# A change to a kernel

A Trainium2 kernel in raw Bass. Each change is traced through the code before it is run; then its result is given, and at the end why.

## The inputs

From the reference program:

~~~python
D_MODEL = 1024
BATCH = 1
SEQ = 1024
DEPTH = 2
DEC_BATCH = 8
DEC_SEQ = 16
PAST_LEN = 512
CHUNK = 64
Q_BLOCK = 128
N_A = DEPTH // 2
N_B = DEPTH - N_A
M_HEADS = 4
M_DK = D_MODEL // (2 * M_HEADS)
M_DV = D_MODEL // M_HEADS
M_QK = M_HEADS * M_DK
M_V = M_HEADS * M_DV
M_PROJ = 2 * M_QK + M_V + D_MODEL + 2 * M_HEADS
DA_HEADS = 8
DA_DH = D_MODEL // (2 * DA_HEADS)
DA_Q = DA_HEADS * 2 * DA_DH
FFN_HIDDEN = -(-8 * D_MODEL // (3 * 256)) * 256
N_BUCKETS = 32
MAX_DISTANCE = 128
EPS = 1e-6
kernel_name = 'yoco_mlstm_diffattn_stream_step'
_drawn_inputs = setup_inputs
def setup_inputs(seed: int = 0) -> dict:
    key = jax.random.key(seed)
    ks = jax.random.split(key, 32)
    nrm = lambda k, shape, s=1.0: jax.random.normal(k, shape, jnp.float32) * s
    D = D_MODEL
    b_gate = jnp.concatenate([nrm(ks[10], (N_A, M_HEADS), 0.1),
                              3.0 + 3.0 * jax.random.uniform(ks[11], (N_A, M_HEADS), jnp.float32)], axis=-1)
    return {
        'x_prompt': nrm(ks[0], (BATCH, SEQ, D)),
        'x_sample': nrm(ks[1], (DEC_BATCH, DEC_SEQ, D)),
        'state_C': nrm(ks[2], (N_A, DEC_BATCH, M_HEADS, M_DV, M_DK), 0.5),
        'state_n': nrm(ks[3], (N_A, DEC_BATCH, M_HEADS, M_DK)),
        'state_m': nrm(ks[4], (N_A, DEC_BATCH, M_HEADS)),
        'cache_k': nrm(ks[5], (DEC_BATCH, PAST_LEN, DA_HEADS, 2, DA_DH)),
        'cache_v': nrm(ks[6], (DEC_BATCH, PAST_LEN, DA_HEADS, 2 * DA_DH)),
        'norm_g': 1.0 + nrm(ks[7], (DEPTH, 4, D), 0.02),
        'mlstm_w_in': nrm(ks[8], (N_A, D, M_PROJ), D ** -0.5),
        'mlstm_b_gate': b_gate,
        'mlstm_g_head': 1.0 + nrm(ks[12], (N_A, M_HEADS, M_DV), 0.02),
        'mlstm_w_out': nrm(ks[13], (N_A, M_V, D), M_V ** -0.5),
        'kv_g': 1.0 + nrm(ks[14], (D,), 0.02),
        'kv_w': nrm(ks[15], (D, 2 * DA_Q), D ** -0.5),
        'rel_bias': nrm(ks[16], (N_BUCKETS, DA_HEADS), 0.5),
        'diff_w_q': nrm(ks[17], (N_B, D, DA_Q), D ** -0.5),
        'diff_lam_q1': nrm(ks[18], (N_B, DA_DH), 0.1),
        'diff_lam_k1': nrm(ks[19], (N_B, DA_DH), 0.1),
        'diff_lam_q2': nrm(ks[20], (N_B, DA_DH), 0.1),
        'diff_lam_k2': nrm(ks[21], (N_B, DA_DH), 0.1),
        'diff_g_head': 1.0 + nrm(ks[22], (N_B, 2 * DA_DH), 0.02),
        'diff_w_o': nrm(ks[23], (N_B, DA_Q, D), DA_Q ** -0.5),
        'ffn_w_in': nrm(ks[24], (DEPTH, D, 2 * FFN_HIDDEN), D ** -0.5),
        'ffn_w_out': nrm(ks[25], (DEPTH, FFN_HIDDEN, D), FFN_HIDDEN ** -0.5),
    }
def setup_inputs(seed=0):
    import zlib
    import numpy as np
    out = dict(_drawn_inputs(seed))
    spreads = {}
    factors = {'kv_g': 2.873, 'diff_g_head': 6.0}
    for name, (base, spread) in spreads.items():
        noise = np.random.default_rng([zlib.crc32(name.encode()), seed]).standard_normal(out[name].shape)
        drawn = base * np.exp(spread * noise) if base else spread * noise
        out[name] = __import__('jax').numpy.asarray(drawn.astype(out[name].dtype))
    for name, factor in factors.items():
        out[name] = (out[name] * factor).astype(out[name].dtype)
    return out
~~~

## The kernel

This version passes the check below. Parts that the changes do not touch are left out, as marked.

~~~python
from contextlib import ExitStack
import math
import numpy as np
import concourse.bass as bass
from concourse import mybir
F32 = mybir.dt.float32
F32R = mybir.dt.float32r
ALU = mybir.AluOpType
ACT = mybir.ActivationFunctionType
AX_X = mybir.AxisListType.X
P = 128
D = 1024
SEQ = 1024
NB = 8
SL = 16
PAST = 512
T = SEQ + NB * SL
NT = T // P
KT = D // P
TC = 384
NC = T // TC
MH = 4
DK = 128
DV = 256
DH = 8
FF = 2816
FG = FF // 256
NBUCK = 32
EPS = 1e-6
LAM_INIT = 0.8 - 0.6 * math.exp(-0.3 * 1)
BIG = 1e30
NEAR = 256
TBL = 384
CONSTS = 9 * 16
C_ID, C_ONE, C_MP, C_MS = 0, 128, 256, 384
C_SELH = 512
C_SELL = C_SELH + MH * P
C_BM = C_SELL + NB
# ... lines 39 to 45 stand in the diff
    c[:, C_ONE:C_ONE + P] = 1.0
    s, t = np.meshgrid(np.arange(P), np.arange(P), indexing="ij")
    c[:, C_MP:C_MP + P] = np.where(s > t, BIG, 0.0)
    c[:, C_MS:C_MS + P] = np.where((s > t) | (s // SL != t // SL), BIG, 0.0)
    for h in range(MH):
        c[h, C_SELH + h * P:C_SELH + (h + 1) * P] = 1.0
    for b in range(NB):
        c[b * SL + SL - 1, C_SELL + b] = 1.0
        c[b * SL:(b + 1) * SL, C_BM + b] = 1.0
    row = np.arange(P) // SL % 2
    c[:, C_SJ] = row == 0
# ... lines 57 to 62 stand in the diff
    r[:, 0:SEQ:P] = 0.0
    r[:, SEQ::SL] = 0.0
    return r
def bucket_onehot():
    rel = np.arange(TBL) - (NEAR - 1)
    half = NBUCK // 2
    exact = half // 2
    n = np.abs(rel)
    large = exact + (np.log(np.maximum(n, 1).astype(np.float32) / np.float32(exact))
                     / np.float32(math.log(128 / exact)) * np.float32(half - exact)).astype(np.int32)
    bucket = np.where(rel > 0, half, 0) + np.where(n < exact, n, np.minimum(large, half - 1))
    return (np.arange(NBUCK)[:, None] == bucket[None, :]).astype(np.float32)
UNITS = {"gates": 1, "q_m": 4, "k_m": 4, "v_m": 8, "o_m": 8, "out_m": 8, "ffn0": 6 * FG,
         "q_a": 8, "k_a": 8, "v_a": 8, "out_a": 8, "ffn1": 6 * FG}
GROUPS = {"norm_in": 1, "gates": 1, "q_m": 4, "k_m": 4, "v_m": 8, "o_m": 8, "out_m": 8,
          "post0": 1, "pre0": 1, "ffn0": 12 * FG, "post1": 1, "pre1": 1, "q_a": 8, "k_a": 8, "v_a": 8,
          "out_a": 8, "post2": 1, "pre2": 1, "ffn1": 12 * FG, "post3": 1}
def starts(sizes):
    at, out = 0, {}
    for name, n in sizes.items():
        out[name] = at
        at += n
    out["end"] = at
    return out
U0 = starts(UNITS)
G0 = starts(GROUPS)
SPLITS = ["in", "out_m", "ffn0", "q_a", "kv_a", "out_a", "ffn1"]
POSTS = ["post0", "post1", "post2", "post3"]
NORMS = ["norm_in", "post0", "pre0", "post1", "pre1", "post2", "pre2", "post3"]
def squares_ready(name, k):
    return KT * (NORMS.index(name) - 1) + k + 1
def squares_used(name, k):
    return (KT - 1) * (NORMS.index(name) - 1) + k + 1
def build(nc, x_prompt, x_sample, state_C, state_n, state_m, cache_k, cache_v, norm_g, mlstm_w_in,
          mlstm_b_gate, mlstm_g_head, mlstm_w_out, kv_g, kv_w, rel_bias, diff_w_q, lam_q1, lam_k1,
          lam_q2, lam_k2, diff_g_head, diff_w_o, ffn_w_in, ffn_w_out, consts, resets, onehot,
          y_prompt, y_sample, p_C, p_n, p_m, p_k, p_v, s_C, s_n, s_m, s_k, s_v):
    ctx = ExitStack()
    with ctx, nc.allow_non_contiguous_dma(reason="a few gates, stabilisers and tables of rows"):
        def sem(name):
            return ctx.enter_context(nc.semaphore(name))
        base = -(-nc.sbuf_base // 32) * 32
        FB = KT * T * 4
        def at(name, off, shape, dt=F32):
            return nc.alloc_sbuf_tensor_at(name, shape, dt, offset=off)
        class Region:
            def __init__(self, lo, hi):
                self.at, self.hi = lo, hi
            def __call__(self, name, shape, dt=F32):
                n = 4 * int(np.prod(shape[1:]))
# ... lines 113 to 117 left out
        F1 = at("F1", base + FB, [P, KT, T])
# ... lines 119 to 125 left out
        CST = keep("CST", [P, C_N])
# ... lines 127 to 186 left out
        QM = r("QM", [P, NB, P])
        C0T = [r(f"C0T{i}", [P, 2, DV]) for i in range(2)]
        KWB = [QM[:, 2 * i:2 * i + 2, :] for i in range(2)]
        r = Region(XB, XB + 2 * FB)
        vp_at = r.at
        VP = r("VP", [P, SEQ // P, D])
        KC = [r(f"KC{i}", [P, 4, 4, P]) for i in range(2)]
        VC = [r(f"VC{i}", [P, 4, 4, P]) for i in range(2)]
        r2 = Region(vp_at, vp_at + 4 * SEQ * D // P)
        KC += [r2(f"KC{i}", [P, 4, 4, P]) for i in range(2, 4)]
        VC += [r2(f"VC{i}", [P, 4, 4, P]) for i in range(2, 4)]
        r2 = Region(r.at, r.at + 4 * DH * NEAR)
        BIAS = r("BIAS", [P, DH, NEAR])
        VNW = [r2(f"VNW{i}", [SL, 4, P]) for i in range(4)]
        r = Region(W[0] + 8192, W[1])
        NSA = r("NSA", [P, NT, P])
        RAWB = r("RAWB", [P, DH, NEAR])
        r = Region(*W)
        ST = r("ST", [P, 24, DH])
        FAR = r("FAR", [P, DH])
        BS = r("BS", [P, 2, 144])
        FARS = r("FARS", [P, 2])
        LAM = r("LAM", [P, 8])
        LQ = r("LQ", [P, 4, 64])
        NEG = r("NEG", [P, 1])
        RL0 = r("RL0", [P, 4])
        SSQ = r("SSQ", [P, 2, DH])
        MSQ = r("MSQ", [P, DH])
        RSTD = r("RSTD", [P, 2, DH])
        JNK = LQ[:, 0:2, :].rearrange("p a b -> p (a b)")
        A = (r.at, nc.sbuf_usable_end)
        r = Region(*A)
        PR = [r(f"PR{j}", [P, SEQ]) for j in range(2)]
        PR2 = [r(f"PRB{j}", [P, SEQ]) for j in range(2)]
        PTS = r("PTS", [P, SEQ // P, P])
        KNAT = r("KNAT", [P, 512])
        r = Region(*A)
        QZ = r("QZ", [P, NB, DH, 32])
        KTS = r("KTS", [P, 4, PAST])
# ... lines 226 to 232 stand in the diff
        OH = r("OH", [NBUCK, TBL])
        RB = r("RB", [NBUCK, DH])
        TBS = r("TBS", [DH, TBL])
        PS = ctx.enter_context(nc.psum_tensor("PS", [P, 8, 512], F32))
        def G(o):
            s = o % 2
            return PS[:, 3 * s:3 * s + 3, 0:TC]
        XS = nc.dram_tensor("xs_scratch", [P, KT, T], F32, kind="Internal").ap()
        VS = nc.dram_tensor("v_scratch", [T, D], F32, kind="Internal").ap()
        TB = nc.dram_tensor("bias_scratch", [DH, TBL], F32, kind="Internal").ap()
        ident = CST[:, C_ID:C_ID + P]
        ones = CST[:, C_ONE:C_ONE + P]
        xp = x_prompt.rearrange("b (t p) d -> p (b t) d", p=P)
        xs = x_sample.rearrange("b s d -> (b s) d")
        yp = y_prompt.rearrange("b (t p) d -> p (b t) d", p=P)
        ys = y_sample.rearrange("b s d -> (b s) d")
        kp = p_k.rearrange("b (t p) h j d -> p (b t) (h j d)", p=P)
        ks = s_k.rearrange("b s h j d -> (b s) (h j d)")
        vp = p_v.rearrange("b (t p) h e -> p (b t) (h e)", p=P)
        vs = s_v.rearrange("b s h e -> (b s) (h e)")
        vsc = VS.rearrange("(t p) d -> p t d", p=P)
        w_in = mlstm_w_in.rearrange("a (k p) m -> p (a k) m", p=P)
        w_out = mlstm_w_out.rearrange("a (k p) m -> p (a k) m", p=P)
        w_kv = kv_w.rearrange("(k p) m -> p k m", p=P)
        w_q = diff_w_q.rearrange("a (k p) m -> p (a k) m", p=P)
        w_o = diff_w_o.rearrange("a (k p) m -> p (a k) m", p=P)
        f_in = ffn_w_in.rearrange("l (k p) m -> p l k m", p=P)
        f_out = ffn_w_out.rearrange("l (g k p) m -> p l g k m", p=P, k=2)
        s_const = sem("s_const")
        g_ready = sem("g_ready")
        g_copied = sem("g_copied")
        s_zero = sem("s_zero")
        w_landed = [sem(f"w_landed{s}") for s in range(2)]
        w_split = sem("w_split")
        unit_free = sem("unit_free")
        group_ready = sem("group_ready")
        group_free = [sem(f"group_free{s}") for s in range(2)]
        x_hi = sem("x_hi")
        x_split = sem("x_split")
# ... lines 272 to 355 left out
        def mlstm_pe(pe):
# ... lines 357 to 360 left out
            for h in range(MH):
                sel = CST[0:MH, C_SELH + h * P:C_SELH + (h + 1) * P]
                pe.matmul(PS[:, B_N, 16 * h:16 * h + 8], sel, ROWS[0:MH, P - 1:SEQ:P], start=True, stop=True)
                mm = pe.matmul(PS[:, B_N, 16 * h + 8:16 * h + 16], sel, ROWS[0:MH, SEQ + SL - 1:T:SL], start=True, stop=True)
            mm.then_inc(l_tr, 1)
            pe.wait_ge(c_landed, 16)
            pe.transpose(PS[:, B_DEN, 0:NBH], N0R[:, :], CST[0:NBH, C_ID:C_ID + NBH]).then_inc(n_tr, 1)
            def q(h, i):
                return F1[:, h, tile(i)]
            def k(h, i):
                return F1[:, MH + h, tile(i)]
# ... lines 372 to 377 left out
            def scores(i):
                if i:
                    pe.wait_ge(l_ct, i)
                for h in range(MH):
                    mm = pe.matmul(PS[:, B_R, h * P:(h + 1) * P], CST[0:MH, C_SELH + h * P:C_SELH + (h + 1) * P],
# ... lines 383 to 468 left out
            pe.matmul(PS[0:NB, B_DEN, 0:MH], CST[:, C_SELL:C_SELL + NB], COL[:, CI:CI + MH], start=True, stop=True).then_inc(n_tr, 1)
# ... lines 470 to 562 left out
        def mlstm_dve(dve):
# ... lines 564 to 578 left out
            def maxima(i):
                dve.wait_ge(l_rbc, i + 1)
                mask = CST[:, C_MS:C_MS + P] if i == NSAM else CST[:, C_MP:C_MP + P]
                dve.tensor_tensor(RM[:, :, :], heads(PS[:, B_R, :]), rep(mask, MH), ALU.add).then_inc(l_rm, 1)
                dve.drain()
            def weights(i):
                dve.wait_ge(l_kn, i + 1)
                if i == NSAM:
                    for h in range(MH):
                        w = dve.tensor_scalar(WB[:, h, :], CST[:, C_BM:C_BM + NB], COL[:, CW + h:CW + h + 1], None, ALU.mult)
                    w.then_inc(l_wb, 1)
                else:
                    if i:
                        dve.wait_ge(l_cup, i)
                    for h in range(MH):
                        w = dve.tensor_scalar(KW[:, h, :], KN[:, h, :], COL[:, CW + h:CW + h + 1], None, ALU.mult)
# ... lines 595 to 599 left out
                dve.tensor_tensor(WT[:, :, :], heads(PS[:, B_S, :]), EE[:, :, :], ALU.mult).then_inc(l_wt, 1)
            def masked_queries():
                for h in range(MH):
                    if h:
                        dve.wait_ge(c_used, NB // 2 * h)
                    dst = bass.AP(QM[:, :, :].tensor, QM[:, :, :].offset, [list(QM[:, :, :].ap[0]), [P + SL, NB], [1, SL]])
                    dve.tensor_copy(dst, F1[:, h, SEQ:T].rearrange("p (b t) -> p b t", t=SL)).then_inc(l_qm, 1)
            def quotients(i):
                dve.wait_ge(l_inter, i + 1)
                dve.wait_ge(l_num, i + 1)
                if i == NSAM:
                    dve.tensor_tensor(QN[:, :, :], PS[:, B_DEN, 16:16 + NBH].rearrange("p (h b) -> p h b", h=MH),
                                      rep(CST[:, C_BM:C_BM + NB], MH), ALU.mult)
                    dve.drain()
                    dve.tensor_reduce(DEN[:, 1, :], QN[:, :, :], AX_X, ALU.add)
                    dve.drain()
                    dve.tensor_tensor(DEN[:, 0, :], DEN[:, 1, :], COL[:, CI:CI + MH], ALU.mult)
                else:
                    dve.tensor_tensor(DEN[:, 0, :], PS[:, B_DEN, 4:8], COL[:, CI:CI + MH], ALU.mult)
                dve.drain()
                dve.tensor_tensor(DEN[:, 1, :], PS[:, B_DEN, 0:4], DEN[:, 0, :], ALU.add)
                dve.drain()
                dve.tensor_scalar(DEN[:, 2, :], DEN[:, 1, :], -1.0, None, ALU.mult)
# ... lines 623 to 631 left out
                for j in range(2):
                    dve.tensor_tensor(HN[:, 2 * j:2 * j + 2, :], PS[:, B_NUM + j, :].rearrange("p (h v) -> p h v", h=2),
                                      ISB[:, 2 * j:2 * j + 2, :], ALU.add)
                dve.drain().then_inc(l_hn, 1)
            def new_state(i):
                dve.wait_ge(l_cup, i + 1)
                for h in range(MH):
                    dve.scalar_tensor_tensor(CT[:, h, :], CT[:, h, :], WS[:, h, i:i + 1],
                                             PS[:, 2 + h // 2, (h % 2) * DV:(h % 2 + 1) * DV], ALU.mult, ALU.add)
                dve.tensor_tensor(CTN[:, :], CTN[:, :], WS[:, :, i], ALU.mult)
                dve.drain()
                dve.tensor_tensor(CTN[:, :], CTN[:, :], PS[:, B_N, 0:MH], ALU.add).then_inc(l_ct, 1)
            def factors(i):
                dve.wait_ge(l_rstd, i + 1)
                dve.tensor_tensor(DEN[:, 7, :], DEN[:, 4, :], DEN[:, 6, :], ALU.mult).then_inc(l_fac, 1)
            def gated(i):
                dve.wait_ge(l_ht, i + 1)
                for m in range(KT):
                    w = dve.scalar_tensor_tensor(F0[:, m, tile(i)], PS[:, B_NUM + m // 4, (m % 4) * P:(m % 4 + 1) * P],
                                                 GM[:, m:m + 1], F0[:, m, tile(i)], ALU.mult, ALU.mult)
# ... lines 652 to 668 left out
            for h in range(MH):
                dve.scalar_tensor_tensor(N08[:, h, :], N08[:, h, :], WS8[:, h:h + 1], PS[0:NB, 0, h * DK:(h + 1) * DK],
                                         ALU.mult, ALU.add)
            dve.drain().then_inc(n_cp, 1)
            for g in range(NBH // 2):
                if g >= 2:
                    dve.wait_ge(c_up, g - 1)
                for n in (2 * g, 2 * g + 1):
                    h, b = n // NB, n % NB
                    w = dve.tensor_scalar(KWB[g % 2][:, n % 2, :], KN[:, h, :], WB[:, h, b:b + 1], None, ALU.mult)
# ... lines 679 to 687 left out
        def update(dve, g):
            dve.wait_ge(c_up, g + 1)
            for n in (2 * g, 2 * g + 1):
                h, b = n // NB, n % NB
                c0 = C0N[:, b * MH + h, :, :].rearrange("p v k -> p (v k)")
                w = dve.scalar_tensor_tensor(c0, c0, WS[:, h, 8 + b:9 + b], PS[:, 2 + g % 2, (n % 2) * DV:(n % 2 + 1) * DV],
                                             ALU.mult, ALU.add)
            w.then_inc(c_new, 1)
        def high_plain(act, high, which):
# ... lines 697 to 700 left out
            else:
                act.wait_ge(o_done, 1)
                high(F1)
        def low_plain(dve, low, which):
            src, n = (F0, 1) if which == "m" else (F1, 5)
            if which == "m":
                dve.wait_ge(st_out, ST_OUT)
            for k in range(KT):
                low(n, k, src[:, k, :])
            dve.drain()
        tb_mm = sem("tb_mm")
        tb_cp = sem("tb_cp")
        tb_out = sem("tb_out")
        at_const = sem("at_const")
        bi_tr = sem("bi_tr")
        bi_cp = sem("bi_cp")
        lam_dve = sem("lam_dve")
        lam_act = sem("lam_act")
        vp_first = sem("vp_first")
        vp_landed = sem("vp_landed")
        kc_landed = [sem(f"kc_landed{i}") for i in range(4)]
        vc_landed = [sem(f"vc_landed{i}") for i in range(4)]
        a_s = [sem(f"a_s{j}") for j in range(2)]
        a_m = [sem(f"a_m{j}") for j in range(2)]
        a_e = [sem(f"a_e{j}") for j in range(2)]
        a_c = sem("a_c")
        a_pt = sem("a_pt")
        a_cp = sem("a_cp")
        a_o = sem("a_o")
        a_ev = sem("a_ev")
        a_rstd = sem("a_rstd")
        a_on = sem("a_on")
        k_tr = sem("k_tr")
        k_cp = sem("k_cp")
        k_sent = sem("k_sent")
        o_tr = sem("o_tr")
        o_cp = sem("o_cp")
        q_z = sem("q_z")
        s_kt = sem("s_kt")
        s_kta = sem("s_kta")
        s_ktd = sem("s_ktd")
# ... lines 742 to 748 stand in the diff
        s_o = sem("s_o")
        s_od = sem("s_od")
        e_sq = sem("e_sq")
        e_sum = sem("e_sum")
        e_rt = sem("e_rt")
        o_done = sem("o_done")
        NQ = SEQ // P
        NI = NQ * DH
        NM = 2 * NB
        PAIRS = [PR, PR2]
        VSTORED = 16 + 32 * (UNITS["v_m"] + UNITS["v_a"])
        def sflat(j, wide, n):
            if wide:
                return PS[:, 2 * j:2 * j + 2, :].rearrange("p b c -> p (b c)")
            return PS[:, 2 * j + n % 2, :]
        def key_tile(c):
            return 0 if c < 2 else NQ if c < 4 else c // 2 - 1
        def key_half(n):
            i, h = n // DH, n % DH
            if i < NQ and h in (0, 2):
                return h // 2 if i == 0 else 2 * i + 2 + h // 2
            if i == 0 and h in (4, 6):
                return 2 + (h - 4) // 2
            return None
        def stat(n, c):
            return ST[:, 12 * (n % 2) + c, 0:1]
        def table_sp(sp):
            sp.wait_ge(tb_cp, 1)
            sp.dma_start(TB, TBS[:, :]).then_inc(tb_out, 16)
        def tables_sp(sp):
            sp.wait_ge(x_split, 5 * KT)
            sp.wait_ge(tb_out, 16)
            sp.dma_start(RAWB[:, :, :], bass.AP(TB.tensor, 0, [[1, P], [TBL, DH], [1, NEAR]])).then_inc(at_const, 16)
            for hg in range(2):
                for h in range(4):
                    for j in range(2):
                        p0 = 32 * h + SL * j
                        sp.dma_start(BS[p0:p0 + SL, hg, :], bass.AP(TB.tensor, (4 * hg + h) * TBL + P - SL, [[1, SL], [1, 144]])
                                     ).then_inc(at_const, 16)
            for n, v in enumerate((lam_q1, lam_k1, lam_q2, lam_k2)):
                sp.dma_start(LQ[:, n, :], bass.AP(v.tensor, v.offset, [[0, P], [1, 64]])).then_inc(at_const, 16)
        def attention_sp(sp):
# ... lines 791 to 794 left out
            def load_keys(m):
                b, hg = m // 2, m % 2
                sp.dma_start(KC[m % 4][:, :, :, :].rearrange("p t h e -> p t (h e)"),
                             cache_k[b, :, 4 * hg:4 * hg + 4].rearrange("(t p) h j d -> p t (h j d)", p=P)).then_inc(kc_landed[m % 4], 16)
            def load_values(m):
                b, hg = m // 2, m % 2
                sp.dma_start(VC[m % 4][:, :, :, :].rearrange("p t h e -> p t (h e)"),
                             cache_v[b, :, 4 * hg:4 * hg + 4].rearrange("(t p) h e -> p t (h e)", p=P)).then_inc(vc_landed[m % 4], 16)
            def load_new(m):
                b, hg = m // 2, m % 2
                sp.dma_start(VNW[m % 4][:, :, :], s_v[b, :, 4 * hg:4 * hg + 4]).then_inc(vc_landed[m % 4], 16)
# ... lines 806 to 813 left out
            for m in range(2, NM):
# ... lines 815 to 817 left out
                if m >= 4:
                    sp.wait_ge(s_o, m - 3)
                load_values(m)
                load_new(m)
        def attention_pool(pool):
            for i in range(NQ):
                pool.wait_ge(a_ev, DH * (i + 1))
                pool.tensor_scalar(MSQ[:, :], SSQ[:, i % 2, :], 1.0 / P, EPS, ALU.mult, ALU.add)
# ... lines 826 to 830 left out
        def attention_pe(pe):
# ... lines 832 to 834 left out
            for c in range(4):
                pe.matmul(PS[:, c, :], CST[:, C_REV:C_REV + P], RAWB[:, 2 * c:2 * c + 2, :].rearrange("p h c -> p (h c)"),
                          start=True, stop=True)
            pe.matmul(PS[:, 4, 0:288], CST[:, C_REVS:C_REVS + P], BS[:, :, :].rearrange("p g c -> p (g c)"), start=True,
                      stop=True).then_inc(bi_tr, 1)
            pe.wait_ge(bi_cp, 1)
            def scores(n):
# ... lines 842 to 844 left out
                for j in range(2):
# ... lines 846 to 848 left out
                    for c in range(0, w, 512):
                        e = min(c + 512, w)
                        mm = pe.matmul(sflat(j, wide, n)[:, c:e], F1[64 * j:64 * j + 64, h, tile(i)],
# ... lines 852 to 862 left out
            def out_half(i, half):
# ... lines 864 to 867 left out
                for k in range(4):
                    mm = pe.transpose(PS[:, 7, k * P:(k + 1) * P], F1[:, 4 * half + k, tile(i)], ident)
# ... lines 870 to 889 left out
                mm.then_inc(a_o, 1)
            scores(0)
            for n in range(NI + 2):
                i, h = n // DH, n % DH
                if n + 1 < NI:
                    scores(n + 1)
                if key_half(n) is not None:
                    keys(key_half(n))
                if h in (4, 6) and 0 < i < NQ:
                    out_half(i - 1, (h - 4) // 2)
                if 1 <= n <= NI:
                    turn(n - 1)
                if n >= 2:
                    values(n - 2)
            out_half(NQ - 1, 0)
            out_half(NQ - 1, 1)
            def s_keys(m):
                pe.wait_ge(kc_landed[m % 4], 16 * (m // 4 + 1))
                if m:
                    pe.wait_ge(s_kta, m)
                    pe.wait_ge(s_ktd, m)
                else:
                    pe.wait_ge(a_e[0], NI)
                    pe.wait_ge(a_e[1], NI)
                for h in range(4):
                    for t in range(4):
                        mm = pe.transpose(PS[:, h, t * P:(t + 1) * P], KC[m % 4][:, t, h, :], ident)
                mm.then_inc(s_kt, 1)
            def s_scores(m):
                b, hg = m // 2, m % 2
                pe.wait_ge(s_kta, m + 1)
                pe.wait_ge(s_ktd, m + 1)
                if m:
                    pe.wait_ge(s_e, m)
                for h in range(4):
                    r0 = 32 * h
                    pe.matmul(PS[r0:r0 + 32, 4, :], QZ[:, b, 4 * hg + h, :], KTS[:, h, :], start=True, stop=True,
                              tile_position=(0, r0))
                    mm = pe.matmul(PS[r0:r0 + 32, 5, 0:SL], QZ[:, b, 4 * hg + h, :],
                                   F0[:, 4 * hg + h, SEQ + b * SL:SEQ + (b + 1) * SL], start=True, stop=True,
# ... lines 930 to 938 stand in the diff
            def s_values(m):
# ... lines 940 to 951 stand in the diff
                s_scores(m)
                if m + 1 < NM:
                    s_keys(m + 1)
# ... lines 955 to 961 stand in the diff
            mm.then_inc(e_sum, 1)
            pe.wait_ge(o_done, 1)
        def attention_act(act):
            def exps(n, j):
                w = (n // DH + 1) * P
                act.wait_ge(a_m[j], n + 1)
                if n >= 2:
                    act.wait_ge(a_pt, n - 1)
                act.activation(PAIRS[n % 2][j][:, 0:w], sflat(j, w > 512, n)[:, 0:w], ACT.Exp, bias=stat(n, 4 + j),
                               accum_out=stat(n, 6 + j))
                act.drain().then_inc(a_e[j], 1)
            def copies(n):
                nk = n // DH + 1
                act.wait_ge(a_pt, n + 1)
                if n:
                    act.wait_ge(a_o, n)
                act.activation(PTS[:, 0:nk, :].rearrange("p k q -> p (k q)"),
                               PS[:, 4:6, :].rearrange("p b c -> p (b c)")[:, 0:nk * P], ACT.Copy).then_inc(a_cp, 1)
            def outs(n):
                i, h = n // DH, n % DH
                act.wait_ge(a_o, n + 1)
                if h == 0 and i >= 2:
                    act.wait_ge(a_rstd, i - 1)
                act.activation(F1[:, h, tile(i)], PS[:, 6, 0:P], ACT.Copy, scale=RL0[:, n % 4:n % 4 + 1])
                act.activation(JNK[:, :], PS[:, 6, 0:P], ACT.Square, scale=RL0[:, n % 4:n % 4 + 1],
                               accum_out=SSQ[:, i % 2, h:h + 1])
                act.drain().then_inc(a_ev, 1)
            def keys(c):
                i, half = key_tile(c), c % 2
                act.wait_ge(k_tr, c + 1)
                if c:
                    act.wait_ge(k_sent, 16 * c)
                act.activation(KNAT[:, :], PS[:, 7, :], ACT.Copy).then_inc(k_cp, 1)
                act.wait_ge(k_cp, c + 1)
                col = slice(512 * half, 512 * half + 512)
                act.dma_start(kp[:, i, col] if i < NQ else ks[:, col], KNAT[:, :]).then_inc(k_sent, 16)
            act.wait_ge(nsv_sent, VSTORED)
            act.wait_ge(lam_dve, 1)
            act.activation(LAM[:, 2:4], LAM[:, 0:2], ACT.Exp).then_inc(lam_act, 1)
# ... lines 1001 to 1014 left out
            def s_keys(m):
                act.wait_ge(s_kt, m + 1)
                if m:
                    act.wait_ge(s_sc, m)
                act.activation(KTS[:, 0:2, :], PS[:, 0:2, :], ACT.Copy).then_inc(s_kta, 1)
            s_keys(0)
            for m in range(NM):
                act.wait_ge(s_m_, m + 1)
                if m:
                    act.wait_ge(s_pt, m)
                act.activation(PSM[:, :], PS[:, 4:6, :].rearrange("p b c -> p (b c)")[:, 0:PAST + SL], ACT.Exp,
                               bias=stat(m, 4), accum_out=stat(m, 6))
                act.drain().then_inc(s_e, 1)
                if m + 1 < NM:
                    s_keys(m + 1)
                act.wait_ge(s_pt, m + 1)
                if m:
                    act.wait_ge(s_o, m)
                act.activation(PTC[:, :, :], PS[:, 6, :].rearrange("p (t r) -> p t r", t=4), ACT.Copy).then_inc(s_pta, 1)
            act.wait_ge(s_od, NM)
            act.activation(SQS[:, :].rearrange("p (h t) -> p h t", h=DH), F1[:, :, SEQ:T], ACT.Square).then_inc(e_sq, 1)
# ... lines 1036 to 1040 left out
        def attention_dve(dve):
# ... lines 1042 to 1052 left out
            dve.tensor_tensor(LQ[:, 0, :], LQ[:, 0, :], LQ[:, 1, :], ALU.mult)
            dve.tensor_tensor(LQ[:, 2, :], LQ[:, 2, :], LQ[:, 3, :], ALU.mult)
            dve.drain()
            dve.tensor_reduce(LAM[:, 0:1], LQ[:, 0, :], AX_X, ALU.add)
            dve.tensor_reduce(LAM[:, 1:2], LQ[:, 2, :], AX_X, ALU.add)
            dve.drain().then_inc(lam_dve, 1)
            dve.wait_ge(lam_act, 1)
            dve.tensor_tensor(LAM[:, 4:5], LAM[:, 3:4], LAM[:, 2:3], ALU.subtract)
            dve.tensor_scalar(LAM[:, 7:8], GD, 1.0 - LAM_INIT, None, ALU.mult)
            dve.drain()
            dve.tensor_scalar(LAM[:, 5:6], LAM[:, 4:5], -LAM_INIT, None, ALU.add)
            dve.drain()
            dve.scalar_tensor_tensor(LAM[:, 6:7], CST[:, C_SJ + 1:C_SJ + 2], LAM[:, 5:6], CST[:, C_SJ:C_SJ + 1], ALU.mult, ALU.add)
            dve.drain()
            def maximum(n, j):
# ... lines 1068 to 1076 left out
                dve.tensor_tensor_reduce(near, near, bias, 1.0, -3e38, ALU.add, ALU.max, stat(n, j))
                if far:
                    dve.tensor_reduce(stat(n, 2 + j), s[:, 0:far], AX_X, ALU.max)
                    dve.drain()
                    dve.scalar_tensor_tensor(stat(n, 4 + j), stat(n, j), stat(n, 2 + j), NEG[:, 0:1], ALU.max, ALU.mult
                                             ).then_inc(a_m[j], 1)
                else:
                    dve.drain()
                    dve.tensor_scalar(stat(n, 4 + j), stat(n, j), -1.0, None, ALU.mult).then_inc(a_m[j], 1)
            def combine(n):
# ... lines 1087 to 1090 left out
                    dve.wait_ge(a_ev, n - 3)
                dve.reciprocal(stat(n, 9), stat(n, 7))
                dve.reciprocal(RL0[:, n % 4:n % 4 + 1], stat(n, 6))
                dve.drain()
                dve.scalar_tensor_tensor(stat(n, 10), stat(n, 6), stat(n, 9), LAM[:, 5:6], ALU.mult, ALU.mult)
                dve.drain()
                p0, p1 = PAIRS[n % 2]
                dve.scalar_tensor_tensor(p0[:, 0:w], p1[:, 0:w], stat(n, 10), p0[:, 0:w], ALU.mult, ALU.add).then_inc(a_c, 1)
            def scale_tile(i):
                dve.wait_ge(a_rstd, i + 1)
                dve.tensor_tensor(F1[:, :, tile(i)], F1[:, :, tile(i)], bc(RSTD[:, i % 2, :], P), ALU.mult).then_inc(a_on, 1)
            def out_half(i, half):
                dve.wait_ge(o_tr, 2 * i + half + 1)
                dve.tensor_scalar(F1[:, 4 * half:4 * half + 4, tile(i)], PS[:, 7, :].rearrange("p (k q) -> p k q", k=4),
                                  LAM[:, 7:8], None, ALU.mult).then_inc(o_cp, 1)
            for n in range(NI + 1):
                if n < NI:
                    maximum(n, 0)
                    maximum(n, 1)
                if n:
                    combine(n - 1)
                i, h = n // DH, n % DH
                if h == 3 and i:
                    scale_tile(i - 1)
                if h in (5, 7) and i:
                    out_half(i - 1, (h - 5) // 2)
            scale_tile(NQ - 1)
            out_half(NQ - 1, 0)
            out_half(NQ - 1, 1)
            dve.wait_ge(a_ev, NI)
            dve.wait_ge(k_sent, 32 * NT)
            dve.drain().then_inc(q_z, 1)
            dve.memset(QZ[:, :, :, :], 0.0)
            dve.drain()
            for j in range(2):
                src = F1[64 * j:64 * j + 64, :, SEQ:T].rearrange("p h (b q) -> p b h q", q=SL)
                dve.tensor_copy(QZ[64 * j:64 * j + 64, :, :, SL * j:SL * j + SL], src)
            dve.drain().then_inc(q_z, 1)
            def s_keys(m):
                dve.wait_ge(s_kt, m + 1)
# ... lines 1131 to 1144 stand in the diff
                dve.wait_ge(s_sc, m + 1)
                s = PS[:, 4:6, :].rearrange("p b c -> p (b c)")
                near = s[:, PAST - P:PAST + SL]
                dve.tensor_tensor_reduce(near, near, BS[:, hg, :], 1.0, -3e38, ALU.add, ALU.max, stat(m, 0))
# ... lines 1149 to 1166 stand in the diff
            dve.drain().then_inc(o_done, 1)
        y_tr = sem("y_tr")
        y_cp = sem("y_cp")
        y_sent = [sem(f"y_sent{i}") for i in range(3)]
        def store_y_pe(pe):
            for i in range(NT):
                if i % 3 == 0:
                    pe.wait_ge(res_ready[0], 3 * KT // 2 + i // 3 + 1)
                    pe.wait_ge(res_ready[1], 3 * KT // 2 + i // 3 + 1)
                if i >= 4:
                    pe.wait_ge(y_cp, i - 3)
                for k in range(KT):
                    mm = pe.transpose(PS[:, 2 * (i % 4) + k // 4, (k % 4) * P:(k % 4 + 1) * P], F0[:, k, tile(i)], ident)
                mm.then_inc(y_tr, 1)
        def store_y_act(act):
            for i in range(NT):
                act.wait_ge(y_tr, i + 1)
                if i >= 3:
                    act.wait_ge(y_sent[i % 3], 16 * (i // 3))
                b = 2 * (i % 4)
                act.activation(XL[i % 3][:, :], PS[:, b:b + 2, :].rearrange("p b c -> p (b c)"), ACT.Copy).then_inc(y_cp, 1)
            act.wait_ge(nsv_sent, VSTORED)
        def store_y_sp(sp):
            for i in range(NT):
                sp.wait_ge(y_cp, i + 1)
                sp.dma_start(yp[:, i, :] if i < NT - 1 else ys, XL[i % 3][:, :]).then_inc(y_sent[i % 3], 16)
            for i in range(3):
                sp.wait_ge(y_sent[i], 48)
        blocks = ctx.enter_context(nc.Block())
        @blocks.sync
        def _(sp):
            def const(dst, src):
                sp.dma_start(dst, src).then_inc(s_const, 16)
            const(CST[:, :], consts)
            const(GROW[0:64, :], norm_g.rearrange("l n (k p) -> (l n k) p", p=P))
            const(GROW[64:72, :], kv_g.rearrange("(k p) -> k p", p=P))
            const(GROW[72:80, :], mlstm_g_head.rearrange("a h (v p) -> (a h v) p", p=P))
            const(GROW[80:81, :], diff_g_head)
            const(OH[:, :], onehot)
            const(RB[:, :], rel_bias)
# ... lines 1207 to 1264 left out
        def _(pool):
# ... lines 1266 to 1274 left out
            def split(par, u, landed):
                pool.wait_ge(w_landed[par], landed)
                pool.wait_ge(unit_free, u + 1)
                pool.tensor_tensor(WHI[par][:, :, :], WRAW[par][:, :, :], bc(bc(ZERO[:, 0], KT), P), ALU.add)
# ... lines 1279 to 1287 left out
            def residual(n):
                for k in range(1, KT, 2):
                    pool.wait_ge(res_mul, n * KT // 2 + k // 2 + 1)
                    pool.tensor_tensor(F0[:, k, :], F0[:, k, :], F1[:, k, :], ALU.add).then_inc(res_ready[1], 1)
# ... lines 1292 to 1306 left out
            pool.memset(F1[:, :, :], 0.0).then_inc(f1_zero, 1)
# ... lines 1308 to 1320 left out
            pool.memset(F1[:, :, :], 0.0).then_inc(f1_zero, 1)
            run(U0["ffn1"] + 2, 64)
            for c in range(NC):
                cols = slice(c * TC, (c + 1) * TC)
                pool.wait_ge(res_mul, 3 * KT // 2 + c + 1)
                pool.tensor_tensor(F0[:, 4:8, cols], F0[:, 4:8, cols], F1[:, 4:8, cols], ALU.add).then_inc(res_ready[1], 1)
        @blocks.tensor
        def _(pe):
# ... lines 1329 to 1457 left out
            pe.transpose(PS[:, 7, 0:81], GROW[:, :], CST[0:81, C_ID:C_ID + 81]).then_inc(g_ready, 1)
# ... lines 1459 to 1504 left out
        def _(act):
# ... lines 1506 to 1519 left out
            def evacuate_squares(name, norm):
                o0 = G0[name]
                def two(i):
                    for j in range(2):
# ... lines 1524 to 1527 left out
                        out = F1[:, bass.ds(j + 2 * i, 1), :].rearrange("p a (c t) -> p (a c) t", c=NC)
# ... lines 1529 to 1621 left out
            act.activation(BR[:, :], BR[:, :], ACT.Ln, bias=CST[0:MH, C_ONE:C_ONE + 1]).then_inc(gate_act, 1)
            act.wait_ge(tb_out, 16)
            evacuate("q_m", F1[:, 0:4, :])
# ... lines 1625 to 1629 left out
            act.dma_start(p_m.rearrange("a b h -> h (a b)"), BR[:, SEQ - 1:SEQ]).then_inc(m_out, 16)
            act.dma_start(s_m.rearrange("a b h -> h (a b)"), BR[:, SEQ + SL - 1::SL]).then_inc(m_out, 16)
            evacuate("k_m", F1[:, 4:8, :], scale=DK ** -0.5)
# ... lines 1633 to 1646 left out
            squares("post1", F1, lambda k: act.wait_ge(group_free[(G0["post1"] - KT + k) % 2], (G0["post1"] - KT + k) // 2 + 2), SQX)
# ... lines 1648 to 1652 left out
            evacuate("q_a", F1, scale=0.125)
# ... lines 1654 to 1667 left out
            squares("post3", F1, lambda k: act.wait_ge(group_free[(G0["post3"] - KT + k) % 2], (G0["post3"] - KT + k) // 2 + 2), SQX)
# ... lines 1669 to 1671 left out
        def _(dve):
            def add_squares(name, k, acc, sq):
# ... lines 1674 to 1677 left out
                if k == 1:
                    dve.tensor_tensor(acc[:, :], sq[0][:, :], sq[1][:, :], ALU.add).then_inc(sq_used, 2)
                else:
                    dve.tensor_tensor(acc[:, :], acc[:, :], sq[k % 2][:, :], ALU.add).then_inc(sq_used, 1)
# ... lines 1682 to 1688 left out
            def norm_split(n, gain):
                for k in range(KT):
                    dve.drain()
                    dve.scalar_tensor_tensor(XN[k % 2][:, :], F0[:, k, :], gain(k), RS[:, :], ALU.mult,
                                             ALU.mult).then_inc(xn_ready, 1)
# ... lines 1694 to 1696 left out
            def residual(gain):
                dve.drain()
                for k in range(KT):
                    w = dve.scalar_tensor_tensor(F1[:, k, :], F1[:, k, :], gain(k), RS[:, :], ALU.mult, ALU.mult)
                    if k % 2:
                        w.then_inc(res_mul, 1)
                        dve.tensor_tensor(F0[:, k - 1, :], F0[:, k - 1, :], F1[:, k - 1, :], ALU.add).then_inc(res_ready[0], 1)
                    else:
                        dve.drain()
            def last_residual(gain):
                dve.drain()
                for c in range(NC):
                    cols = slice(c * TC, (c + 1) * TC)
                    for k in (4, 5, 6, 7, 0, 1, 2, 3):
                        w = dve.scalar_tensor_tensor(F1[:, k, cols], F1[:, k, cols], gain(k), RS[:, cols], ALU.mult, ALU.mult)
# ... lines 1712 to 1714 left out
                    dve.tensor_tensor(F0[:, 0:4, cols], F0[:, 0:4, cols], F1[:, 0:4, cols], ALU.add).then_inc(res_ready[0], 1)
            def ffn(name):
                o0, l = G0[name], FFN_L[name]
                h0 = 2 * FG * l
                def up(o, t, g, n):
# ... lines 1720 to 1722 left out
                    dve.tensor_tensor(HF[:, :, :], G(o), SG[:, :, :], ALU.mult).then_inc(group_free[o % 2], 1)
# ... lines 1724 to 1728 left out
                def group(g, last):
# ... lines 1730 to 1732 left out
                    for m in range(KT):
                        o = o0 + 1 + n + m
                        dve.wait_ge(group_ready, o + 1 + 12 * g)
                        f = F1[:, m, :].rearrange("p (c t) -> p c t", c=NC)
                        dve.tensor_tensor(f, f, G(o), ALU.add).then_inc(group_free[o % 2], 1)
# ... lines 1738 to 1762 left out
            dve.tensor_scalar(c3(IG), G(o)[0:MH], BG[0:MH, 0:1], None, ALU.add)
            dve.tensor_scalar(c3(LF), G(o)[32:32 + MH], BG[32:32 + MH, 0:1], None, ALU.add).then_inc(group_free[o % 2], 1)
# ... lines 1765 to 1769 left out
            dve.tensor_tensor_scan(BR[:, :], RR[:, :], LF[:, :], 0.0, ALU.mult, ALU.add)
# ... lines 1771 to 1773 left out
            for c in range(SEQ // P):
# ... lines 1775 to 1777 left out
                dve.tensor_tensor(M0[:, c + 1:c + 2], RR[:, c * P + P - 1:c * P + P], BR[:, c * P + P - 1:c * P + P], ALU.add)
                dve.drain()
            for b in range(NB):
                cc = slice(SEQ + b * SL, SEQ + (b + 1) * SL)
                dve.tensor_tensor_scan(RR[:, cc], IG[:, cc], IG[:, cc], M0[:, 9 + b:10 + b], ALU.max, ALU.max)
            dve.drain()
            def by_chunk(t, sample):
                return (t[:, SEQ:T].rearrange("p (c t) -> p c t", t=SL) if sample
                        else t[:, 0:SEQ].rearrange("p (c t) -> p c t", t=P))
            for sample in (False, True):
                m0 = M0[:, 9:9 + NB] if sample else M0[:, 0:SEQ // P]
                dve.tensor_tensor(by_chunk(LF, sample), bc(m0, SL if sample else P), by_chunk(RR, sample), ALU.subtract)
            dve.drain().then_inc(gate_dve, 1)
            dve.tensor_copy(ROWS[32:32 + MH, :], IG[:, :])
            dve.tensor_tensor(BR[:, :], BR[:, :], RR[:, :], ALU.add)
            dve.wait_ge(gate_act, 2)
            for sample in (False, True):
                n = SL if sample else P
# ... lines 1796 to 1834 left out
_OUTS = [(1, SEQ, D), (NB, SL, D), (1, 1, MH, DV, DK), (1, 1, MH, DK), (1, 1, MH), (1, SEQ, DH, 2, 64),
         (1, SEQ, DH, 128), (1, NB, MH, DV, DK), (1, NB, MH, DK), (1, NB, MH), (NB, SL, DH, 2, 64), (NB, SL, DH, 128)]
# ... lines 1837 to 1853 left out
~~~

## The check

Each version is built for the chip and then run in the instruction-level simulator with its race detector on. The run must end, and the outputs must be finite and agree with the reference within bounds. A version can fail by a data race, a semaphore race, a deadlock, NaN or inf, wrong values, a read of memory that it has not written, or a refusal by the build. The simulator fills memory that was never written with NaN and refuses most reads of bytes that still belong to an earlier tile.

## Change 1, to the kernel above

~~~diff
--- before.py
+++ after.py
@@ -39,7 +39,8 @@
 C_SJ = C_BM + NB
 C_REV = C_SJ + 2
 C_REVS = C_REV + P
-C_N = C_REVS + P
+C_SUM = C_REVS + P
+C_N = C_SUM + 64
 def constants():
     c = np.zeros((P, C_N), np.float32)
     c[:, C_ID:C_ID + P] = np.eye(P)
@@ -57,6 +58,8 @@
     c[:, C_SJ + 1] = row == 1
     c[:, C_REV:C_REV + P] = np.eye(P)[::-1]
     c[:, C_REVS:C_REVS + P] = s == t // SL * SL + SL - 1 - t % SL
+    r = np.arange(P)
+    c[r, C_SUM + r // 32 * SL + r % SL] = 1.0
     return c
 def reset_row():
     r = np.ones((MH, T), np.float32)
@@ -226,7 +229,7 @@
         PSM = r("PSM", [P, PAST + SL])
         PTC = r("PTC", [P, 4, P])
         PTN = r("PTN", [SL, P])
-        OSUM = r("OSUM", [P, 4, SL])
+        ON = r("ON", [P, P])
         SQS = QZ[:, 0:4].rearrange("p b h q -> p (b h q)")
         RSS = QZ[:, 4:8].rearrange("p b h q -> p (b h q)")
         r = Region(base + FB, base + 2 * FB)
@@ -742,7 +745,8 @@
         s_sc = sem("s_sc")
         s_m_ = sem("s_max")
         s_e = sem("s_e")
-        s_c = sem("s_c")
+        s_on = sem("s_on")
+        s_ot = sem("s_ot")
         s_pt = sem("s_pt")
         s_pta = sem("s_pta")
         s_ptd = sem("s_ptd")
@@ -930,9 +934,7 @@
                                    tile_position=(0, r0))
                 mm.then_inc(s_sc, 1)
             def s_turn(m):
-                pe.wait_ge(s_c, m + 1)
-                if m:
-                    pe.wait_ge(s_od, m)
+                pe.wait_ge(s_e, m + 1)
                 for t in range(4):
                     pe.transpose(PS[:, 6, t * P:(t + 1) * P], PSM[:, tile(t)], ident)
                 pe.transpose(PS[0:SL, 7, 0:P], PSM[:, PAST:PAST + SL], ident).then_inc(s_pt, 1)
@@ -940,12 +942,22 @@
                 pe.wait_ge(s_pta, m + 1)
                 pe.wait_ge(s_ptd, m + 1)
                 pe.wait_ge(vc_landed[m % 4], 32 * (m // 4 + 1))
+                for t in range(4):
+                    for h in range(4):
+                        r0 = 32 * h
+                        pe.matmul(PS[r0:r0 + 32, 7, P:2 * P], PTC[:, t, r0:r0 + 32], VC[m % 4][:, t, h, :], start=t == 0,
+                                  stop=False, tile_position=(0, r0))
                 for h in range(4):
-                    out = PS[:, 7, P + 32 * h:P + 32 * h + 32]
-                    for t in range(4):
-                        pe.matmul(out, VC[m % 4][:, t, h, :], PTC[:, t, 32 * h:32 * h + 32], start=t == 0, stop=False)
-                    mm = pe.matmul(out, VNW[m % 4][:, h, :], PTN[:, 32 * h:32 * h + 32], start=False, stop=True)
+                    r0 = 32 * h
+                    mm = pe.matmul(PS[r0:r0 + 32, 7, P:2 * P], PTN[:, r0:r0 + 32], VNW[m % 4][:, h, :], start=False,
+                                   stop=True, tile_position=(0, r0))
                 mm.then_inc(s_o, 1)
+            def s_sum(m):
+                pe.wait_ge(s_on, m + 1)
+                if m:
+                    pe.wait_ge(s_od, m)
+                pe.matmul(PS[:, 7, 2 * P:2 * P + 64], ON[:, :], CST[:, C_SUM:C_SUM + 64], start=True, stop=True
+                          ).then_inc(s_ot, 1)
             s_keys(0)
             pe.wait_ge(q_z, 2)
             for m in range(NM):
@@ -955,7 +967,10 @@
                 if m:
                     s_values(m - 1)
                 s_turn(m)
+                if m:
+                    s_sum(m - 1)
             s_values(NM - 1)
+            s_sum(NM - 1)
             pe.wait_ge(e_sq, 1)
             for c in range(2):
                 mm = pe.matmul(PS[:, c, :], ones, SQS[:, 512 * c:512 * (c + 1)], start=True, stop=True)
@@ -1131,14 +1146,16 @@
                 if m:
                     dve.wait_ge(s_sc, m)
                 dve.tensor_copy(KTS[:, 2:4, :], PS[:, 2:4, :]).then_inc(s_ktd, 1)
+            def s_scale(m):
+                dve.wait_ge(s_o, m + 1)
+                if m:
+                    dve.wait_ge(s_ot, m)
+                dve.tensor_scalar(ON[:, :], PS[:, 7, P:2 * P], stat(m, 8), LAM[:, 6:7], ALU.mult, ALU.mult).then_inc(s_on, 1)
             def s_out(m):
                 b, hg = m // 2, m % 2
-                dve.wait_ge(s_o, m + 1)
-                o = PS[:, 7, P:2 * P].rearrange("p (h j q) -> p h j q", j=2, q=SL)
-                dve.tensor_copy(OSUM[:, :, :], o[:, :, 1, :])
-                dve.drain()
-                dve.tensor_tensor(F1[:, 4 * hg:4 * hg + 4, SEQ + b * SL:SEQ + (b + 1) * SL], o[:, :, 0, :], OSUM[:, :, :],
-                                  ALU.add).then_inc(s_od, 1)
+                dve.wait_ge(s_ot, m + 1)
+                dve.tensor_copy(F1[:, 4 * hg:4 * hg + 4, SEQ + b * SL:SEQ + (b + 1) * SL],
+                                PS[:, 7, 2 * P:2 * P + 64].rearrange("p (h q) -> p h q", q=SL)).then_inc(s_od, 1)
             s_keys(0)
             for m in range(NM):
                 b, hg = m // 2, m % 2
@@ -1149,18 +1166,21 @@
                 dve.tensor_reduce(stat(m, 2), s[:, 0:PAST - P], AX_X, ALU.max)
                 dve.drain()
                 dve.scalar_tensor_tensor(stat(m, 4), stat(m, 0), stat(m, 2), NEG[:, 0:1], ALU.max, ALU.mult).then_inc(s_m_, 1)
+                if m + 1 < NM:
+                    s_keys(m + 1)
                 dve.wait_ge(s_e, m + 1)
                 dve.reciprocal(stat(m, 8), stat(m, 6))
                 dve.drain()
-                dve.tensor_scalar(PSM[:, :], PSM[:, :], stat(m, 8), LAM[:, 6:7], ALU.mult, ALU.mult).then_inc(s_c, 1)
-                if m + 1 < NM:
-                    s_keys(m + 1)
+                if m:
+                    s_scale(m - 1)
+                dve.wait_ge(s_pt, m + 1)
+                dve.tensor_copy(PTN[:, :], PS[0:SL, 7, 0:P]).then_inc(s_ptd, 1)
                 if m:
                     s_out(m - 1)
-                dve.wait_ge(s_pt, m + 1)
-                dve.tensor_copy(PTN[:, :], PS[0:SL, 7, 0:P]).then_inc(s_ptd, 1)
                 dve.drain()
+            s_scale(NM - 1)
             s_out(NM - 1)
+            dve.drain()
             dve.wait_ge(e_rt, 1)
             fs = F1[:, :, SEQ:T]
             dve.scalar_tensor_tensor(fs, fs, LAM[:, 7:8], RSS[:, :].rearrange("p (h t) -> p h t", h=DH), ALU.mult, ALU.mult)
~~~

### Trace

1. Hunks in order.
- `C_SUM` added, `C_N` grows by 64 columns (CST +256 B per partition).
- `constants()` sets `c[r, C_SUM + r//32*SL + r%SL] = 1`.
- `OSUM` [P,4,16] becomes `ON` [P,128] (+256 B).
- Semaphore `s_c` goes; `s_on`, `s_ot` come.
- PE `s_turn` waits on `s_e` only; the waits on `s_c` and `s_od` go.
- PE `s_values` writes `PS[r0:r0+32, 7, P:2*P]` in four column tiles.
- New PE `s_sum` writes bank 7 columns 256:320.
- PE loop: `s_sum(m-1)` after `s_turn(m)`, and one at the tail.
- DVE `s_scale` added; `s_out` now copies columns 256:320 of bank 7 into F1.
- DVE loop: `s_keys` earlier, `s_scale(m-1)` before the PTN copy, `s_out(m-1)` after it; tail additions.

2. Is the new layout right? A probability row is 32h+16j+q. `PTC[:, t, r0:r0+32]` as stationary gives output rows r0..r0+31 over 128 value columns. `s_scale` multiplies each row by 1/sum and by `LAM[:, 6:7]`, which is selected by j through C_SJ. `ON.T @ C_SUM` sends row r to column 16·(r//32)+r%16 = 16h+q, so j=0 and j=1 add. `s_out` reads this as (h q) with e on partitions, and F1 wants e on partitions, h, q. The algebra holds.

3. Do the four accumulations disturb each other's written bits? For t=0 each h starts in its own 32-partition quadrant. The Trainium skill's PSUM page says a first matmul clears the bank only on the quadrants it writes. h=1 leaves quadrant 0 alone, and t=1..3 plus the PTN matmul add. The PTN transposes of `s_turn(m)` and the start of `s_sum` also clear bits in bank 7, but only after `s_values(m-1)` has issued its last matmul. Matmuls run in order on PE, so no group is cut.

4. Operand legality: `s_scale` has one PSUM tensor input, writes fp32 SBUF, and its two scalars are [P,1] fp32. `s_sum` has K=128, M=128, N=64, within one bank. The PTN matmul has K=16 from partition 0 and output at r0, matching column tile r0. None is refused by a printed line.

5. Space: CST grows 256 B and ON 256 B; the totals cannot be formed from the printed regions. `CONSTS = 9 * 16` still counts nine loads, as CST remains one load. C_SUM is written by `constants()` and lands with `const(CST[:, :], consts)`; the input's declared shape is in left-out lines.

6. PSM: `s_turn(m)` reads PSM after `s_e >= m+1`, and ACT's exp(m+1) waits `s_pt >= m+1`. The scale in place is gone, so `s_c` had no remaining duty. PSM is ordered.

7. ON and stat: trip 1's `s_scale(0)` reads stat(0,8), slot 0, column 8, written in trip 0 and drained; trip 1 writes slot 1. Trip 5 uses slot 0 for m-1=4 and slot 1 for itself. ON is rewritten by `s_scale(m)` only after `s_ot >= m`, hence after PE read the earlier one. The last `s_scale(15)` waits `s_o` 16 and `s_ot` 15.

8. Deadlock? Trip 1: PE scores(1) needs s_e 1; keys(2); values(0) needs s_pta 1, s_ptd 1; turn(1) needs s_e 2; sum(0) needs s_on 1. DVE trip 1 needs s_sc 2, then keys(2) needs s_kt 3, then s_e 2, then scale(0) needs s_o 1, PTN copy needs s_pt 2, out(0) needs s_ot 1. Each is produced earlier on its engine. Trip 15 skips keys, and the tail sum(15) needs s_on 16 and s_od 15, both reached. No cycle appears.

9. Byte overlap in bank 7: `s_values(m)` rewrites 128:256 after `s_sum(m-1)` waited `s_on >= m`, so the scale's read is over. `s_sum(m)` waits `s_od >= m` before rewriting 256:320. `s_turn(m)` rewrites 0:128 after `s_values(m-1)` waited `s_ptd >= m`. The bytes are ordered; the bank is another question.

10. Removed waits: `s_turn(m)` used to wait `pe.wait_ge(s_od, m)`, so PE touched bank 7 again only after DVE's `s_out(m-1)` had read it. Does any line replace it? In trip 1, `s_values(0)` raises s_o to 1, and PE goes on to `s_turn(1)` once s_e is 2. DVE, on s_o = 1, runs `s_scale(0)`, reading `PS[:, 7, P:2*P]`, all quadrants. PE's fifth transpose writes `PS[0:SL, 7, 0:P]`, quadrant 0 of the same bank. `s_turn(1)` waits for neither s_on nor s_od, so DVE's read and PE's write are unordered.

11. Is there a tighter pair? After `s_scale(0)` raises s_on to 1, PE may start `s_sum(0)`: its only wait in trip 1 is `s_on >= 1`, and it writes columns 256:320 of bank 7 on all partitions. DVE's next instruction is `tensor_copy(PTN, PS[0:SL, 7, 0:P])`, needing only s_pt = 2, which PE raised just before `s_sum(0)`. `s_sum` waits for no s_ptd. Both become ready at about the same moment, PE writing and DVE reading bank 7, quadrant 0.

12. A middle trip, m=7, repeats this: `s_sum(6)` waits s_on 7 and s_od 6, while the PTN copy of trip 7 raises s_ptd to 8, which nothing in `s_sum(6)` awaits. A third pair: `s_values(7)` waits s_ptd 8, but `s_out(6)` comes after that increment and reads columns 256:320, so PE may write 128:256 during it. The last loop trip, m=15, has the same pair with `s_sum(14)`; the tail's `s_values(15)` can meet `s_out(14)`.

13. Do disjoint columns excuse it? The PSUM page says two engines on one bank and quadrant at once collide even at different addresses, and that guarding must be by bank × quadrant. The removed `s_od` wait was what kept those accesses apart.

14. Remaining tail: the added drain follows `s_out(15)`, and ACT's squares wait `s_od >= 16`. That closes cleanly.

15. Ranking: values, liveness and byte ordering hold. The bank 7 conflict between PE and DVE first arises in trip 1, at `s_turn(1)` or `s_sum(0)` against `s_scale(0)` or the PTN copy, and recurs every trip. The forecast is a data race by PSUM bank conflict.

Verdict before the run: it fails with a data race (chance of passing: 12 in 100).

### Result

The version failed with a data race.

~~~text
PsumBankConflict: PSUM bank conflict (core 0): DVE READ(PS) and the earlier PE WRITE(PS) both use PSUM bank 7, partitions 0-31, and nothing orders them: the earlier instruction is PE instruction #10723 and engine DVE is only synchronized with PE instructions through #10718.
Prior Instruction I-7527 :  PE Matmult out=[dt.float32@PS_set+3584:[[4096, 16], [1, 128]]] in=[dt.float32@CST_59_set:[[1362, 128], [1, 128]], dt.float32@PSM_151_set+512:[[528, 128], [1, 16]]] start_tensor_calc=True stop_tensor_calc=True is_transpose=True tile_size=(128, 32) tile_position=(0, 0)  update:S[s_pt]++1
Current Instruction I-15084 : DVE TensorScalarPtr wait:S[s_o]>=1 out=[dt.float32@ON_154_set:[[128, 128], [1, 128]]] in=[dt.float32@PS_set+3712:[[4096, 128], [1, 128]], dt.float32@ST_132_set+64:[[192, 128], [1, 1]], dt.float32@LAM_136_set+6:[[8, 128], [1, 1]]] op0=AluOpType.mult reverse0=False op1=AluOpType.mult reverse1=False apply_transpose=False is_tensor_scalar_addr=False is_scalar_tensor_tensor=False is_tensor_tensor_scan=False negate_second_output=False  update:S[s_on]++1
~~~

## Trying a fix

Step 10 found it: PE #10723 is the fifth transpose of `s_turn(1)`; the DVE instruction is `s_scale(0)`, waiting for `s_o` 1. Bank 7, partitions 0-31, lacks an order from DVE back to PE. Steps 11 and 12 name the other two pairs needing waits.

~~~diff
--- before.py
+++ after.py
@@ -936,8 +936,12 @@
             def s_turn(m):
                 pe.wait_ge(s_e, m + 1)
+                if m:
+                    pe.wait_ge(s_on, m)
                 for t in range(4):
                     pe.transpose(PS[:, 6, t * P:(t + 1) * P], PSM[:, tile(t)], ident)
                 pe.transpose(PS[0:SL, 7, 0:P], PSM[:, PAST:PAST + SL], ident).then_inc(s_pt, 1)
             def s_values(m):
+                if m:
+                    pe.wait_ge(s_od, m)
                 pe.wait_ge(s_pta, m + 1)
                 pe.wait_ge(s_ptd, m + 1)
@@ -955,6 +959,5 @@
             def s_sum(m):
                 pe.wait_ge(s_on, m + 1)
-                if m:
-                    pe.wait_ge(s_od, m)
+                pe.wait_ge(s_ptd, min(m + 2, NM))
                 pe.matmul(PS[:, 7, 2 * P:2 * P + 64], ON[:, :], CST[:, C_SUM:C_SUM + 64], start=True, stop=True
                           ).then_inc(s_ot, 1)
~~~

Each PE write to bank 7 now follows the preceding DVE read: `s_on` before the transposes, `s_ptd` before the sum, `s_od` before the values. The awaited DVE work needs only earlier PE work, so no cycle arises; `min(m + 2, NM)` keeps the tail count at 16. The remaining risk is a hidden fault in the column tiles, whose 16-row `PTN` matmuls join 128-row groups, or in left-out lines. Passing is likely. Chance of passing: 86 in 100.

The patched version passed the check.

The pass bears out the cause, and the patch cures the fault: it orders the accesses themselves. It was not run on a chip. No run tested any of the three new waits alone. The `s_on` wait stands before all five transposes, though the bank 6 ones need no such order, so their overlap with `s_scale` is given up. The change's new layout and `s_sum` stay.

## Why change 1 failed

The Trainium skill's PSUM page gives the deciding rule: guard by bank and quadrant, not by address. It measured a TensorE write overlapping a VectorE read, disjoint columns included, as a `PSUM_COLLISION` error, so the hazard is real on a chip whenever the two overlap in time. Before the change, the `s_od` wait in `s_turn` kept PE behind DVE's last read of the bank.

The trace in hindsight. Step 10 decided it, and step 13 supplied the bank and quadrant rule. Step 13's last sentence holds only for the pair with `s_turn`: `s_sum` is new, so the removed `s_od` wait had never ordered it against the `PTN` copy, and `s_values(m)` had its own `s_ptd` wait, which covered `s_out(m-1)` until the change moved `s_out` behind the `PTN` copy. The printed 1362-column row confirms the 64 added constant columns.

Step 5 rested partly on left-out lines for the nine loads and the space total; the run reached the sample phase, so neither stopped the build.

Steps 11 and 12 named two further faults: `s_sum` against the PTN copy, and `s_values` against a late `s_out`. The failing run stopped before showing either. In the patched version `s_sum` waits on `s_ptd` and `s_values` waits on `s_od`, which orders both pairs.

To carry over. When a change drops a semaphore wait or adds PSUM stages, list every access by each engine to a shared bank and 32-partition quadrant, disjoint columns included. For each neighbouring pair on two engines, name the wait, or the chain of waits, that orders it.
